# A change to a kernel

A Trainium2 kernel in raw Bass. Each change is traced through the code before it is run; then its result is given, and at the end why.

## The inputs

From the reference program:

~~~python
D_MODEL = 1024
BATCH = 1
SEQ = 256
DEPTH = 2
DEC_BATCH = 8
DEC_SEQ = 8
PAST_LEN = 1024
PAGE_SIZE = 128
N_A_LAYERS = DEPTH // 2
N_B_LAYERS = DEPTH - N_A_LAYERS
POOL_WINDOWS = (2, 4, 8, 16)
N_POOL_GROUPS = len(POOL_WINDOWS)
POOL_GROUP_DIM = D_MODEL // N_POOL_GROUPS
POOL_STATE = max(POOL_WINDOWS) - 1
N_HEADS = 16
HEAD_DIM = D_MODEL // N_HEADS
N_KV_HEADS = 4
HEADS_PER_KV = N_HEADS // N_KV_HEADS
CMP_BLOCK = 32
CMP_STRIDE = 16
CMP_HIDDEN = 2 * HEAD_DIM
SEL_BLOCK = 64
N_SEL = 16
WINDOW = 512
Q_BLOCK = 128
SEL_Q_BLOCK = 64
N_PAGED_SLOTS = 4
ROPE_THETA = 10000.0
SCALE = HEAD_DIM ** -0.5
N_GROUPS = 4
EXPERTS_PER_GROUP = 4
N_EXPERTS = N_GROUPS * EXPERTS_PER_GROUP
D_EXPERT = 512
TOP_K_INNER = 2
EPS = 1e-6
NEG = -1e30
TINY = 1e-30
BIG = 1e4
kernel_name = 'yoco_pool_nsa_hmoe_step'
~~~

The reference program's inputs, by name, type and shape:

~~~text
x_prompt: float32 [1, 256, 1024]
x_sample: float32 [8, 8, 1024]
state_pool: float32 [1, 8, 15, 1024]
cache_kv: float32 [80, 128, 4, 4, 64]
page_table: int32 [8, 8]
state_win: float32 [8, 512, 2, 4, 64]
norm_mix: float32 [2, 1024]
norm_ffn: float32 [2, 1024]
pool_w: float32 [1, 4, 256, 256]
pool_scale: float32 [1, 1024]
kv_norm: float32 [1024]
w_kv: float32 [1024, 1536]
k_norm: float32 [3, 64]
cmp_pe: float32 [2, 32, 64]
cmp_w1: float32 [2, 2048, 128]
cmp_b1: float32 [2, 128]
cmp_w2: float32 [2, 128, 64]
w_qg: float32 [1, 1024, 1072]
q_norm: float32 [1, 64]
w_o: float32 [1, 1024, 1024]
router_group: float32 [2, 1024, 4]
router_expert: float32 [2, 1024, 16]
w_gate_up: float32 [2, 16, 1024, 1024]
w_down: float32 [2, 16, 512, 1024]
~~~

## The kernel

This version passes the check below. Parts that the changes do not touch are left out, as marked.

~~~python
# ... lines 1 to 3 stand in the diff
F32 = mybir.dt.float32
F32R = mybir.dt.float32r
I32 = mybir.dt.int32
ALU = mybir.AluOpType
ACT = mybir.ActivationFunctionType
AX = mybir.AxisListType
P = 128
D = 1024
KD = D // P
SEQ, NSEQ, STEPS = 256, 8, 8
NEWTOK = NSEQ * STEPS
TOK = SEQ + NEWTOK
TILE_ROWS = (P, P, NEWTOK)
NT = len(TILE_ROWS)
PAST, PAGE = 1024, 128
NPAGE = PAST // PAGE
WIN = 512
# ... lines 21 to 24 left out
HD, NH, NKV = 64, 16, 4
# ... lines 26 to 31 left out
NSB = PAST // SELB + 1
NE, NG, EPG, FE = 16, 4, 4, 512
CAP = 64
# ... lines 35 to 38 left out
NCONST = {"C": 0, "CA": 0}
# ... lines 40 to 48 left out
ARENA = 45152
class Map:
    WKV, WQG = 0, 12288
# ... lines 52 to 54 left out
    QROPE = 31248
    XT2 = 35344
# ... lines 57 to 78 left out
    RAW = (25360, 40528)
    SEL = (19216, 34384)
    HIDB = 29456
    CV = HIDB + 2 * 256
    PC = CV + 2 * NKV * HD
    DIAG = PC + 2 * 64
# ... lines 85 to 92 stand in the diff
class Steps:
    def __init__(self, eng, sem, base=0):
        self.eng, self.sem, self.n, self.base = eng, sem, 0, base
    def add(self, ins):
        ins.then_inc(self.sem, 1)
        self.n += 1
        self.eng.wait_ge(self.sem, self.base + self.n)
def build(nc, I, O):
    with ExitStack() as ctx:
        def sb(name, shape, dtype=F32):
            return ctx.enter_context(nc.sbuf_tensor(name, shape, dtype))
        M = {}
        M["H"] = sb("residual", [P, NT, D])
        M["C"] = sb("constants", [P, NCONST["C"]])
        M["gT"] = sb("gainsT", [P, 5, KD])
        M["stat"] = sb("row_stats", [P, 64])
# ... lines 109 to 126 stand in the diff
        with weight_ring(nc, M, 1):
# ... lines 128 to 139 stand in the diff
def clear_sems(nc, M):
    nc.clear_and_free_semaphores(M["sems"])
    M["sems"] = []
    nc.all_engine_barrier()
def const(M, name, rows=P):
    table, at, w = CONST[name]
    return M[table][0:rows, at:at + w]
def row_sums(act, scratch, stat, src, summed, rooted, scaled):
    for i, rows in enumerate(TILE_ROWS):
        act.activation(scratch[0:rows, :], src[0:rows, i, :], ACT.Square,
                       accum_out=stat[0:rows, i:i + 1]).then_inc(summed, 1)
        act.wait_ge(summed, i + 1)
    act.wait_ge(scaled, 1)
    act.activation(stat[:, 8:8 + NT], stat[:, 4:4 + NT], ACT.Sqrt).then_inc(rooted, 1)
HIDDEN_FIRST = (2, 4, 6)
def pool_operands(M):
    A, at = M["A"], 6 * D
# ... lines 157 to 159 left out
    return A[:, 0:D], A[:, D:2 * D], A[:, 5 * D:6 * D], PM, PW
class Ahead:
    FREE = 10
    def __init__(self, nc, M):
        words = M["ring"][:, :, :, :].rearrange("p r a n -> p (r a n)")
        at = lambda unit, n: words[:, unit * 2 * D:unit * 2 * D + n]
        self.W1 = at(self.FREE + 4, 4096).rearrange("p (k h i n) -> p k h i n", k=2, h=2, i=8)
        self.RAW = [at(u, 4096).rearrange("p (g k n) -> p g k n", g=NPAGE, k=2) for u in (self.FREE + 2, self.FREE)]
# ... lines 168 to 189 stand in the diff
                    pe.wait_ge(self.copied, 2 * (s - 1) + kind + 1)
            n = NKV * NPAGE * (PAGE // CHUNK)
            at = M["ps"][6 + kind][:, 1 - half:1 - half + n].rearrange("p (g n c) -> p g n c", g=NKV, n=NPAGE)
            for i in range(4 * part, 4 * part + 4):
                rhs = self.RAW[s % 2][:, :, kind, i * 32:(i + 1) * 32].rearrange("p n (g c) -> p g n c", g=NKV)
# ... lines 195 to 198 left out
    def copy(self, nc, act, M, m, stage):
        act.wait_ge(self.hidden, m + 1)
        nc.scalar.copy(stage, M["ps"][6 + m % 2][:, 1:257]).then_inc(self.copied, 1)
    def store(self, sp, M, s, stage):
        sp.wait_ge(self.copied, 2 * s + 2)
        sp.dma_start(M["hidden_first"][s], stage).then_inc(self.stored, 16)
def pool_mixer(nc, I, O, M):
    A, H, XT, ps, ahead = M["A"], M["H"], M["XT"], M["ps"], M["ahead"]
# ... lines 207 to 214 stand in the diff
        sem = lambda n: new_sem(nc, M, n)
        x_in = [sem(f"x_landed{i}") for i in range(NT)]
        gain_in, scale_in, mats_in, weights_in, consts_in = (sem("pool_gain_landed"), sem("pool_scale_landed"),
                                                             sem("pool_mats_landed"), sem("pool_weights_landed"),
                                                             sem("constants_landed"))
        cleared, summed, scaled, rooted = sem("stats_cleared"), sem("pool_summed"), sem("pool_scaled"), sem("pool_rooted")
        chain, xn_ready = sem("pool_chain"), sem("pool_xn_ready")
        mixed, mix_copied = sem("pool_mixed"), sem("pool_mix_copied")
        projected, added, stored = sem("pool_projected"), sem("pool_added"), sem("pool_stored")
        block = ctx.enter_context(nc.Block())
        @block.sync
        def _(sp):
            sp.dma_start(M["pages"][:, :], I["page_ids"]).then_inc(ahead.pages_in, 16)
            for i, rows in enumerate(TILE_ROWS):
                src = I["x_prompt"][0, i * P:(i + 1) * P, :] if i < 2 else \
                    I["x_sample"].rearrange("b t d -> (b t) d")
                sp.dma_start(H[0:rows, i, :], src).then_inc(x_in[i], 16)
# ... lines 232 to 238 stand in the diff
            sp.dma_start(PW, I["pool_w"][0].rearrange("g (k p) n -> p g k n", p=P)).then_inc(weights_in, 16)
# ... lines 240 to 248 stand in the diff
            sp.dma_start(O["new_pool_prompt"][0, 0], XN[P - STATE:P, 1, :]).then_inc(stored, 16)
# ... lines 250 to 259 stand in the diff
                act.wait_ge(x_in[i], 16)
                act.activation(scratch[0:rows, :], H[0:rows, i, :], ACT.Square, accum_out=stat[0:rows, i:i + 1]).then_inc(summed, 1)
                act.wait_ge(summed, n + 1)
            act.wait_ge(scaled, 1)
            act.activation(stat[:, 8:8 + NT], stat[:, 4:4 + NT], ACT.Sqrt).then_inc(rooted, 1)
            for c in range(KD):
                act.wait_ge(mixed, c + 1)
                nc.scalar.copy(XT[:, c, :], ps[c % 2][:, 0:TOK]).then_inc(mix_copied, 1)
        @block.vector
        def _(dve):
            st = Steps(dve, chain)
            V = nc.vector
            V.memset(stat[:, :], 1.0).then_inc(cleared, 1)
# ... lines 273 to 276 left out
            dve.wait_ge(summed, 2)
# ... lines 278 to 294 left out
        def _(pe):
# ... lines 296 to 309 left out
            pe.wait_ge(weights_in, 16)
            pe.wait_ge(mix_copied, KD)
            for i, rows in enumerate(TILE_ROWS):
                for half in range(2):
# ... lines 314 to 316 left out
                    for g in (2 * half, 2 * half + 1):
                        for k in range(2):
                            last = pe.matmul(ps[2 + n % 4][0:rows, (g % 2) * GD:(g % 2 + 1) * GD],
                                             XT[:, 2 * g + k, i * P:i * P + rows], PW[:, g, k, :],
                                             start=(k == 0), stop=(k == 1))
                    last.then_inc(projected, 1)
            ahead.hide(nc, pe, M, 6, 8)
def row_rstd(nc, dve, st, stat, summed, scaled, rooted, width):
    dve.wait_ge(summed, NT)
    nc.vector.tensor_scalar(stat[:, 4:4 + NT], stat[:, 0:NT], 1.0 / width, EPS, ALU.mult, ALU.add)\
# ... lines 327 to 380 stand in the diff
PAIRS = NE // 2
UNITS = KD + NF
RING = 16
EARLY = 5
BATCH = 8
NBATCH = NE // BATCH
# ... lines 387 to 397 stand in the diff
        e, at, src = 2 * pair + j // 4, 2 * P * (j % 4), I["w_gate_up"]
    else:
        e, at, src = 2 * pair + j % 2, 2 * P * ((j - KD) // 2), I["w_down"]
    sp.dma_start(M["ring"][:, n % RING], src[layer][e, at:at + 2 * P, :].rearrange("(a p) n -> p a n", p=P))\
        .then_inc(M["unit_in"][n % RING], 16)
def ffn(nc, I, M, layer):
    with ExitStack() as ctx:
        def sb(name, shape, dtype=F32):
            return ctx.enter_context(nc.sbuf_tensor(f"ffn{layer}_{name}", shape, dtype))
        R = {
            "comb": sb("weights", [P, NT, NE]), "comb_over": sb("weights_over", [P, NT, NE]),
            "combp": sb("weight_parts", [P, NT, NE, 2], F32R), "member": sb("member", [P, NT, NE]),
            "rank": sb("rank", [P, NT, NE]), "list": sb("over_list", [1, 3 * NE]),
            "over": sb("over_ids", [1, MAXOVER + 1], I32),
# ... lines 412 to 418 stand in the diff
def ffn_front(nc, I, M, R, layer):
    H, XT, ps, stat, XP = M["H"], M["XT"], M["ps"], M["stat"], R["xp"]
    XN = M["A"][:, 0:NT * D].rearrange("p (i n) -> p i n", i=NT)
    scratch, square, gain = XN[:, 0, :], XN[:, 1, :], M["A"][:, 3 * D:4 * D]
    WR = M["A"][:, 4 * D:4 * D + KD * (NG + NE)].rearrange("p (k n) -> p k n", k=KD)
    STAGE = M["A"][:, 4352:4352 + 1024].rearrange("p (s k n) -> p s k n", s=2, k=2)
    ident, first, ahead = const(M, "ident"), const(M, "first"), M["ahead"]
    T = router_tables(R)
    with ExitStack() as ctx:
        sem = lambda n: new_sem(nc, M, f"front{layer}_" + n)
        gain_in, w_in, summed, scaled, rooted, chain = (sem("gain_landed"), sem("router_weights_landed"), sem("summed"),
                                                        sem("scaled"), sem("rooted"), sem("chain"))
        xn_ready, high, turned, by_dve, by_act = (sem("xn_ready"), sem("high_ready"), sem("turned"),
# ... lines 432 to 434 left out
        block = ctx.enter_context(nc.Block())
        @block.sync
        def _(sp):
            sp.dma_start(gain, I["norm_ffn"][layer:layer + 1, :].broadcast_to([P, D])).then_inc(gain_in, 16)
            for cols, name in ((slice(0, NG), "router_group"), (slice(NG, NG + NE), "router_expert")):
                sp.dma_start(WR[:, :, cols], I[name][layer].rearrange("(k p) n -> p k n", p=P)).then_inc(w_in, 16)
            if layer:
                for n in range(EARLY):
# ... lines 443 to 449 stand in the diff
            sp.dma_start(M["spill"], XT[:, :, :].rearrange("p k t -> p (k t)")).then_inc(spilled, 16)
            if layer == 0:
                ahead.store(sp, M, 1, STAGE[:, 1].rearrange("p k n -> p (k n)"))
                load_unit(sp, I, M, layer, ahead.FREE + 1)
                sp.wait_ge(ahead.stored, 32)
            sp.wait_ge(spilled, 16)
        @block.scalar
        def _(act):
            def square_rows(n, i):
                rows = TILE_ROWS[i]
                act.activation(scratch[0:rows], H[0:rows, i, :], ACT.Square, accum_out=stat[0:rows, i:i + 1]).then_inc(summed, 1)
                act.wait_ge(summed, n + 1)
            def copy_high(i):
                rows = TILE_ROWS[i]
                act.wait_ge(xn_ready, i + 1)
                nc.scalar.copy(XP[0:rows, 0, i, :], XN[0:rows, i, :]).then_inc(high, 1)
# ... lines 466 to 486 left out
        def _(pool):
            for i, rows in enumerate(TILE_ROWS[:-1]):
                pool.wait_ge(high, i + 1)
                nc.gpsimd.tensor_tensor(XP[0:rows, 1, i, :], XN[0:rows, i, :], XP[0:rows, 0, i, :].bitcast(F32), ALU.subtract)
# ... lines 491 to 550 left out
            V.tensor_tensor(WR, WR, M["gT"][:, (1, 4)[layer], :].unsqueeze(2).broadcast_to([P, KD, NG + NE]), ALU.mult)\
# ... lines 552 to 611 left out
    at, T = [0], {}
# ... lines 613 to 629 left out
def router_weights(nc, dve, M, R, exp_in, exp_out, ready, chain):
    V, T = nc.vector, router_tables(R)
    st = Steps(dve, chain)
# ... lines 633 to 670 left out
def reach(eng, sem, value):
    if value > 0:
        eng.wait_ge(sem, value)
def moe(nc, I, M, R, layer):
    H, ps, XP, RW = M["H"], M["ps"], R["xp"], M["ring"]
    ident, slots = const(M, "ident"), const(M, "slots")
    unit_in, used, early_hidden = M["unit_in"], M["unit_used"], M["ahead"]
    FH = FE // 2
    NM = 2 * NT
    with ExitStack() as ctx:
# ... lines 681 to 687 stand in the diff
        YP = sb("down_parts", [P, 2, 2, FE], F32R)
        WS = sb("slot_weight", [P, 2])
        sem = lambda n: new_sem(nc, M, f"moe{layer}_{n}")
# ... lines 691 to 695 left out
        block = ctx.enter_context(nc.Block())
# ... lines 697 to 705 left out
        def _(sp):
            if layer == 0:
                sp.wait_ge(early_hidden.hidden, 6)
                for n in range(early_hidden.FREE + 2, RING):
                    load_unit(sp, I, M, layer, n)
                early_hidden.store(sp, M, 2, early_hidden.last.rearrange("p k n -> p (k n)"))
                sp.wait_ge(early_hidden.stored, 48)
                load_unit(sp, I, M, layer, early_hidden.FREE)
# ... lines 714 to 719 stand in the diff
                n = KD * b + c
                if c == 0:
                    pe.wait_ge(sg, b + 1)
# ... lines 723 to 824 left out
        def _(act):
            A = nc.scalar
# ... lines 827 to 853 left out
            T = router_tables(R)
# ... lines 855 to 871 left out
        def _(dve):
# ... lines 873 to 915 left out
            add_sums(PAIRS - 1, 0, NM)
            dve.wait_ge(added, NM * PAIRS)
def moe_over(nc, I, M, R, layer):
    H, ps, comb, stat, gT, gi = M["H"], M["ps"], R["comb_over"], M["stat"], M["gT"], (1, 4)[layer]
    with ExitStack() as ctx:
# ... lines 921 to 926 stand in the diff
        XT, SIL, HDN = part(at, KD, TOK), part(at + KD * TOK, NF, TOK), part(at + (KD + NF) * TOK, NF, TOK)
        sem = lambda n: new_sem(nc, M, f"over{layer}_{n}")
# ... lines 929 to 931 left out
        DG, ident = part(at + (KD + 2 * NF) * TOK, NT, P), const(M, "ident")
        diag, wide, normed = sem("scales_on_diagonal"), sem("scales_spread"), sem("x_normed")
        block = ctx.enter_context(nc.Block())
        def over_list(eng, body, before=None):
# ... lines 936 to 944 left out
        def _(sp):
            def load_x():
                sp.dma_start(XT[:, :, :].rearrange("p k t -> p (k t)"), M["spill"]).then_inc(x_in, 16)
            def load(k, e):
                sp.wait_ge(turn, k + 1)
                sp.dma_start(GU[:, :, :], I["w_gate_up"][layer][bass.ds(e, 1)].rearrange("a (k p) n -> p (a k) n", p=P))\
                    .then_inc(w_in, 16)
                sp.dma_start(DN[:, :, :], I["w_down"][layer][bass.ds(e, 1)].rearrange("a (k p) n -> p (a k) n", p=P))\
                    .then_inc(w_in, 16)
            over_list(sp, load, load_x)
# ... lines 955 to 981 left out
        def _(act):
            def expert(k, e):
                for f in range(NF):
                    act.wait_ge(pair, k * NF + (f + 1))
                    act.activation(SIL[:, f, :], ps[2 * f][:, 0:TOK], ACT.Silu).then_inc(silu, 1)
            over_list(act, expert)
# ... lines 988 to 1014 left out
def store_result(nc, O, M):
    with ExitStack() as ctx:
        stored = new_sem(nc, M, "y_stored")
        block = ctx.enter_context(nc.Block())
        @block.sync
        def _(sp):
            for i, rows in enumerate(TILE_ROWS):
                dst = O["y_prompt"][0, i * P:(i + 1) * P, :] if i < 2 else O["y_sample"].rearrange("b t d -> (b t) d")
                sp.dma_start(dst, M["H"][0:rows, i, :]).then_inc(stored, 16)
            sp.wait_ge(stored, 16 * NT)
def view(M, at, *dims):
    n = 1
# ... lines 1027 to 1056 stand in the diff
    GAIN, SQ = view(M, Map.GAIN24, 24, HD), view(M, Map.SQ, 24, HD)
    t1, t2 = view(M, Map.ROT, 24, HD // 2), view(M, Map.ROT + 24 * HD // 2, 24, HD // 2)
    gates = M["gates"]
# ... lines 1060 to 1066 stand in the diff
    def place(i, m):
        n = i * NC + m
        return (ps[n % 8], slice(0, P)) if i < NT - 1 else (ps[4 + m // 2], slice(m % 2 * NEWTOK, m % 2 * NEWTOK + NEWTOK))
# ... lines 1070 to 1076 left out
    ident, stepsel, seqsel = const(M, "ident"), const(M, "stepsel", NEWTOK), const(M, "seqsel", NEWTOK)
    def query_pair(which, i, j, h):
        rows = TILE_ROWS[i]
        src, at = ((HEADS, 8), (QR, 0))[which]
# ... lines 1081 to 1083 left out
        rows = TILE_ROWS[i]
# ... lines 1085 to 1088 left out
        for which in range(2):
# ... lines 1090 to 1093 left out
    for which in range(2):
# ... lines 1095 to 1097 left out
    NB = len(batches)
    LATE = 10
    with ExitStack() as ctx:
        sem = lambda n: new_sem(nc, M, "proj_" + n)
        weights_in, gains_in = M["weights_in"], sem("gains_landed")
        product, copied, parts = sem("product_ready"), sem("product_copied"), sem("part_copied")
        squared, scaled, rooted = sem("squares_ready"), sem("mean_ready"), sem("root_ready")
# ... lines 1105 to 1113 stand in the diff
            sp.dma_start(O["new_win_sample"][:, 0:WIN - STEPS], I["state_win"][:, STEPS:WIN]).then_inc(stored, 16)
            W1 = view(M, Map.W1, 2, 2, 8, HID)
            CR = view(M, Map.CHUNKS, 2, 8 * NKV, 2, HD)
            for i in range(NT):
                if i == 2:
                    sp.wait_ge(turned, 1)
# ... lines 1120 to 1128 left out
                else:
# ... lines 1130 to 1135 left out
                    sp.wait_ge(copied, NT * NC)
                    sp.dma_start(O["new_kv_sample"].rearrange("b t s g d -> (b t) (s g d)"),
                                 KV[0:NEWTOK, i, :]).then_inc(stored, 16)
                    for b in range(NSEQ):
                        sp.dma_start(O["new_win_sample"][b, WIN - STEPS:WIN].rearrange("t s g d -> t (s g d)"),
# ... lines 1141 to 1150 stand in the diff
                        pe.wait_ge(copied, n - 7)
                    bank, _ = place(i, c)
                    for k in range(KD):
                        last = pe.matmul(bank[:, 0:w], T[:, k, i * P:(i + 1) * P], W[:, k, at:at + w],
                                         start=(k == 0), stop=(k == KD - 1))
                    last.then_inc(product, 1)
            pe.wait_ge(copied, 8)
            for m in range(0, NC, 2):
                for k in range(KD):
                    for x in range(2):
                        T, W, at, w = chunks[orders[NT - 1][m + x]]
# ... lines 1162 to 1165 left out
            for n, (srcs, w, dst) in enumerate(batches):
                if n == 0:
                    pe.wait_ge(copied, 2 * NC)
# ... lines 1169 to 1179 left out
            pe.wait_ge(copied, NT * NC)
# ... lines 1181 to 1189 left out
        def _(act):
            def square_heads(i, rows, flat):
                act.wait_ge(copied, i * NC + heads_from[i])
                act.wait_ge(parts, 2 * (i + 1))
                if i:
                    act.wait_ge(scaled, i)
                act.activation(SQ[0:rows].rearrange("p h d -> p (h d)"), flat, ACT.Square).then_inc(squared, 1)
# ... lines 1197 to 1202 stand in the diff
                         [(flat[:, KW:2 * KW], 0), (WN[0:rows, i, KW:2 * KW], KW)],
                         [(HEADS[0:rows, i, 8:16].rearrange("p (h g) d -> p g h d", g=2), 0)],
                         [(HEADS[0:rows, i, 16:24].rearrange("p (h g) d -> p g h d", g=2), 0)],
                         [(gates[0:rows, i, :], 0)]]
                for m, c in enumerate(orders[i]):
# ... lines 1208 to 1211 left out
                    for last, (dst, at) in zip((len(dests[c]) == 1, True), dests[c]):
# ... lines 1213 to 1216 left out
                        act.activation(dst, src, ACT.Copy, scale=stat[r, 12 + i:13 + i]).then_inc(copied if last else parts, 1)
                if heads_from[i] == NC:
                    square_heads(i, rows, flat)
            act.wait_ge(copied, NT * NC)
            act.activation(gates[:, :, :], gates[:, :, :], ACT.Sigmoid).then_inc(parts, 1)
            for n in list(range(LATE)) + list(range(LATE + 1, len(batches), 2)):
                act.wait_ge(turned, n + 1)
                copy_batch(n, True).then_inc(by_act, 1)
        @block.vector
# ... lines 1226 to 1232 stand in the diff
                st.add(V.tensor_reduce(stat[r, 16:40], SQ[r], AX.X, ALU.add))
                V.tensor_scalar(stat[r, 40:64], stat[r, 16:40], 1.0 / HD, EPS, ALU.mult, ALU.add).then_inc(scaled, 1)
                dve.wait_ge(rooted, i + 1)
                st.add(V.reciprocal(stat[r, 40:64], stat[r, 16:40]))
                x = HEADS[r, i]
                st.add(V.tensor_tensor(x, x, stat[r, 40:64].unsqueeze(2).broadcast_to([rows, 24, HD]), ALU.mult))
# ... lines 1239 to 1267 left out
        def _(pool):
            pool.wait_ge(turned, 1)
            nc.gpsimd.memset(view(M, Map.QBN, 4 * 2 * P), 0.0)
            nc.gpsimd.memset(view(M, Map.W2, 2 * 3 * HD), 0.0)
            nc.gpsimd.memset(view(M, Map.CVP, NKV * 3 * HD), 0.0)
            nc.gpsimd.memset(view(M, Map.VP, 2 * 2 * NKV * 3 * HD), 0.0).then_inc(zeroed, 1)
            pool.wait_ge(zeroed, 1)
            for i in range(2):
                nc.gpsimd.tensor_copy(VP[:, i, 0, :, HD:2 * HD], KV4[:, i, 3].rearrange("p (g d) -> p g d", g=NKV))
                nc.gpsimd.tensor_copy(VP[:, i, 1, :, HD:2 * HD], WN2[:, i, 1].rearrange("p (g d) -> p g d", g=NKV))
def page_id(sp, I, M, b, pg, name):
    return sp.value_load(M["pages"][0:1, bass.ds(b * NPAGE + pg, 1)], min_val=0, max_val=I[name].shape[0] - 1)
HIDDEN_HERE = tuple(b for b in range(NSEQ) if b not in HIDDEN_FIRST)
def load_raw_pages(sp, I, M, b, s):
    RAW = view(M, Map.RAW[s], NPAGE, 2 * 256)
    for pg in range(NPAGE):
        which = page_id(sp, I, M, b, pg, "pages_raw")
        sp.dma_start(RAW[:, pg], I["pages_raw"][bass.ds(which, 1)].rearrange("a p n -> p (a n)")).then_inc(M["raw_in"][s], 16)
def load_sequence(sp, I, M, b, s):
    W, S = view(M, Map.SEL[s] + NPAGE * 512, 4 * WIN), view(M, Map.SEL[s], NPAGE, 512)
# ... lines 1288 to 1291 left out
    for pg in range(NPAGE):
        which = page_id(sp, I, M, b, pg, "pages_sel")
# ... lines 1294 to 1296 left out
        half = slice(par * HD, (par + 1) * HD)
# ... lines 1298 to 1301 left out
def samples(nc, I, O, M):
    ps, OT = M["ps"], M["XT"]
# ... lines 1304 to 1309 left out
    RAW = [view(M, at, NPAGE, 2, 256) for at in Map.RAW]
    HIDB, GIVEN = view(M, Map.HIDB, 2, 256), view(M, Map.GIVEN, 2, 256)
    NB = NCS + 1
# ... lines 1313 to 1318 left out
    SEL = [view(M, at, NPAGE, 512) for at in Map.SEL]
# ... lines 1320 to 1323 left out
    PR, PT, DG = [view(M, at, NCOL) for at in Map.PROW], view(M, Map.PT, 14, P), view(M, Map.DIAG, 2, P)
# ... lines 1325 to 1330 left out
    ident, blockones, headsum, iota = const(M, "ident"), const(M, "blockones"), const(M, "headsum"), const(M, "iota")
# ... lines 1332 to 1336 left out
    with ExitStack() as ctx:
        sem = lambda n: new_sem(nc, M, "smp_" + n)
        w_in, rows_in, small_in = M["cmp_weights_in"], M["cmp_rows_in"], sem("small_landed")
        rturned, rcopied, placed, rhidden, biased = (sem("rows_turned"), sem("rows_copied"), sem("position_placed"),
                                                     sem("rows_hidden_ready"), sem("bias_ready"))
# ... lines 1342 to 1344 left out
        raw_in, sequence_in, given_in = M["raw_in"], M["sequence_in"], sem("given_landed")
        hidden, gelu, ck, cv, cv_out = (sem("hidden_ready"), sem("gelu_ready"), sem("ck_ready"), sem("cv_ready"),
                                        sem("cv_copied"))
        squared, ss, mean, root, ckt = (sem("ck_squared"), sem("ck_summed"), sem("mean_ready"), sem("root_ready"),
# ... lines 1349 to 1354 left out
        scaled, turned, copied, summed, own = (sem("scales_ready"), sem("probs_turned"), sem("turned_copied"),
# ... lines 1356 to 1360 left out
        oturned, out, chain, cleared = sem("out_turned"), sem("out_copied"), sem("chain"), sem("mask_ends_cleared")
        block = ctx.enter_context(nc.Block())
        ROUNDS = range(NSEQ + 2)
        @block.sync
        def _(sp):
            sp.dma_start(W2[:, :, HD:2 * HD], I["cmp_w2"].rearrange("k p n -> p k n")).then_inc(small_in, 16)
            sp.dma_start(PEC, I["cmp_pe"]).then_inc(small_in, 16)
            sp.dma_start(B1, I["cmp_b1T"]).then_inc(small_in, 16)
            sp.dma_start(KG[:, :], I["k_gainT"]).then_inc(small_in, 16)
            def load_given(sp, s):
                if s:
                    sp.wait_ge(gelu, 2 * HIDDEN_FIRST[s - 1] + 2)
                sp.dma_start(GIVEN.rearrange("p k n -> p (k n)"), M["hidden_first"][s]).then_inc(given_in, 16)
            sp.wait_ge(M["rows_stored"], 16 * (4 + NSEQ))
            load_raw_pages(sp, I, M, 0, 0)
            load_sequence(sp, I, M, 0, 0)
            sp.wait_ge(rturned, 2)
            load_raw_pages(sp, I, M, 1, 1)
            load_sequence(sp, I, M, 1, 1)
            load_given(sp, 0)
            for i in range(2, NSEQ):
                if i < len(HIDDEN_HERE):
                    sp.wait_ge(hidden, 2 * i - 2)
                    load_raw_pages(sp, I, M, HIDDEN_HERE[i], i % 2)
                sp.wait_ge(summed, i - 1)
                load_sequence(sp, I, M, i, i % 2)
                if i in HIDDEN_FIRST[:-1]:
                    load_given(sp, HIDDEN_FIRST.index(i) + 1)
        @block.gpsimd
        def _(pool):
            for b in range(NSEQ):
                if b >= 2:
                    pool.wait_ge(cscore, b - 1)
                queries_of(nc, QSN, QBN, b, b % 2, qbn)
                if b >= 2:
                    pool.wait_ge(score, 4 * (b - 1))
                queries_of(nc, QSR, QBR, b, b % 2, qbr)
            pool.wait_ge(qbr, 4 * NSEQ)
            pool.wait_ge(hidden, 2 * len(HIDDEN_HERE))
            nc.gpsimd.memset(PCM[:, :, :, NCP:], 0.0).then_inc(padded, 1)
        @block.tensor
        def _(pe):
            def turn_rows():
                pe.wait_ge(rows_in, 64)
                for kind in range(2):
                    for i in range(8):
                        for g in range(NKV):
                            last = pe.transpose(ps[kind][:, (i * NKV + g) * NCH:(i * NKV + g + 1) * NCH],
                                                CR[0:NCH, kind, i * NKV + g].rearrange("c r d -> c (r d)"),
                                                ident[0:NCH, 0:NCH])
                    last.then_inc(rturned, 1)
# ... lines 1412 to 1628 left out
        def _(act):
            A = nc.scalar
# ... lines 1631 to 1662 left out
            def softmax(b):
                s = b % 2
                act.wait_ge(negmax, b + 1)
                for n, dst, src, br in ((5, slice(WCOL, NCOL), ps[2][:, 0:WIN], 1),
# ... lines 1667 to 1669 left out
                    act.activation(PR[s][:, dst], src, ACT.Exp, bias=sm[:, s, br:br + 1], scale=SCALE,
                                   accum_out=sm[:, s, n:n + 1]).then_inc(expd, 1)
# ... lines 1672 to 1869 left out
def attend_prompt(nc, I, M):
    ps, OT, H, gates = M["ps"], M["XT"], M["H"], M["gates"]
# ... lines 1872 to 1877 left out
    DG = view(M, Map.PP + 8 * SEQ + 4 * NH * CHUNK + 128, 1, 4, P)
    sm = view(M, Map.SMALL, 2, 16)
    causal = const(M, "causal").rearrange("p (t k) -> p t k", t=2)
    ident = const(M, "ident")
    WO = view(M, Map.WO, KD, D)
# ... lines 1883 to 1891 left out
        sem = lambda n: new_sem(nc, M, "attp_" + n)
        score, masked, negmax, expd, scaled = (sem("scores_ready"), sem("scores_masked"), sem("negmax_ready"),
                                               sem("exp_ready"), sem("scales_ready"))
        turned, copied, summed, out, chain = (sem("probs_turned"), sem("turned_copied"), sem("values_summed"),
                                              sem("out_copied"), sem("chain"))
        product, shifted, added = sem("out_product_ready"), sem("out_product_shifted"), sem("out_product_added")
        block = ctx.enter_context(nc.Block())
        @block.sync
        def _(sp):
            sp.dma_start(WO, I["w_o"][0].rearrange("(k p) n -> p k n", p=P)).then_inc(wo_in, 16)
# ... lines 1902 to 2053 left out
            def add(src, tile, rows, half):
                hv = H[0:rows, tile, half * 512:(half + 1) * 512]
                V.tensor_tensor(hv, src, hv, ALU.add).then_inc(added, 1)
# ... lines 2057 to 2083 left out
        table, at, w = CONST[name]
# ... lines 2085 to 2109 left out
    half = HD // 2
# ... lines 2111 to 2154 left out
    pages = x["cache_kv"]
# ... lines 2156 to 2166 left out
    feed, I, O = {}, {}, {}
# ... lines 2168 to 2170 left out
        I[name] = nc.dram_tensor(f"in_{name}", a.shape, mybir.dt.from_np(a.dtype), kind="ExternalInput").ap()
# ... lines 2172 to 2176 left out
~~~

## The check

Each version is built for the chip and then run in the instruction-level simulator with its race detector on. The run must end, and the outputs must be finite and agree with the reference within bounds. A version can fail by a data race, a semaphore race, a deadlock, NaN or inf, wrong values, a read of memory that it has not written, or a refusal by the build. The simulator fills memory that was never written with NaN and refuses most reads of bytes that still belong to an earlier tile. The race detector takes semaphore waits and drains, with what follows from them, as order. Queue order serves between TensorE's matmuls and transposes, except in the row-tile case below; on another engine it does not order a compute instruction's write after an earlier compute instruction's read, whatever the distance. It also counts as data races, when nothing orders them, two engines on one PSUM bank and 32-partition quadrant, reads included; two matmuls from different row tiles of one tiling mode into one bank and quadrant; and two Pool instructions in which different Q7 cores both read or both write the same 16 partitions, the cores being counted from each operand's start partition. A wait on an engine's compute instruction covers its earlier compute instructions. Most reads of SBUF or PSUM bytes last written under another tensor's name are refused, padding included.

## Change 1, to the kernel above

~~~diff
--- before.py
+++ after.py
@@ -1,3 +1,4 @@
+import math
 from contextlib import ExitStack, contextmanager
 import concourse.bass as bass
 from concourse import mybir
@@ -85,8 +86,9 @@
     PT = DIAG + 2 * P
     PROW = (QBR + 512, PT + 14 * P)
     CHUNKS = 34384
+    UPPER = 34384
     GIVEN = 44640
-    WO = 33664
+    WO = 34384
     PTC = HEADS
     PTP = PTC + 2 * NKV * P + NKV * HD
     PP = 25088
@@ -109,18 +111,21 @@
         M["gates"] = sb("gates", [P, NT, 3 * NH])
         M["pages"] = sb("page_ids", [1, NSEQ * NPAGE], I32)
         M["kgain"] = sb("compressed_key_gain", [P, 1])
+        M["arena"] = sb("arena", [P, KD * TOK + Map.UPPER])
         M["sems"] = []
         M["ps"] = [ctx.enter_context(nc.psum_tensor(f"bank{i}", [P, 512], F32)) for i in range(8)]
         M["spill"] = nc.dram_tensor("ffn_input_T", [P, KD * TOK], F32, kind="Internal").ap()
         M["hidden_first"] = nc.dram_tensor("hidden_first", [len(HIDDEN_FIRST), P, 512], F32, kind="Internal").ap()
+        M["kv_in"] = [nc.alloc_semaphore(f"key_value_weights_landed{c}") for c in range(3)]
         with weight_ring(nc, M, 0):
             M["ahead"] = Ahead(nc, M)
-            with region(nc, M, "a", 12800):
+            with region(nc, M, "a", RING * 2 * D, 11776):
                 pool_mixer(nc, I, O, M)
             ffn(nc, I, M, 0)
         clear_sems(nc, M)
-        with region(nc, M, "b", ARENA), nc.sbuf_tensor("attention_constants", [P, NCONST["CA"]], F32) as CA:
+        with region(nc, M, "b", 0, ARENA - Map.UPPER), nc.sbuf_tensor("attention_constants", [P, NCONST["CA"]], F32) as CA:
             M["CA"] = CA
+            M["sems"] += M["kv_in"]
             M["wo_in"] = new_sem(nc, M, "w_o_landed")
             stage_attention(nc, I, O, M)
         clear_sems(nc, M)
@@ -128,12 +133,15 @@
             ffn(nc, I, M, 1)
         store_result(nc, O, M)
 @contextmanager
-def region(nc, M, tag, words):
-    with nc.sbuf_tensor("modelT_" + tag, [P, KD, TOK], F32) as XT, \
-            nc.sbuf_tensor("arena_" + tag, [P, words], F32) as A:
-        M["XT"], M["A"] = XT, A
+def region(nc, M, tag, at, words):
+    M["XT"] = piece(M, at, P, KD, TOK)
+    with nc.sbuf_tensor("upper_" + tag, [P, words], F32) as M["A"]:
         yield
-        del M["XT"], M["A"]
+    del M["XT"], M["A"]
+def piece(M, at, *dims):
+    v = M["arena"][0:dims[0], at:at + math.prod(dims[1:])]
+    names = "abc"[:len(dims) - 1]
+    return v.rearrange(f"p ({' '.join(names)}) -> p {' '.join(names)}", **dict(zip(names, dims[1:])))
 def new_sem(nc, M, name):
     M["sems"].append(nc.alloc_semaphore(name))
     return M["sems"][-1]
@@ -168,22 +176,25 @@
         self.last = at(self.FREE, 512).rearrange("p (k n) -> p k n", k=2)
         self.pages_in = new_sem(nc, M, "page_ids_landed")
         self.w_in = [new_sem(nc, M, f"ahead_weights_landed{k}") for k in range(2)]
-        self.raw_in = [new_sem(nc, M, f"ahead_pages_landed{s}") for s in range(2)]
+        self.raw_in = [new_sem(nc, M, f"ahead_pages_landed{s}") for s in range(len(HIDDEN_FIRST))]
+        self.odd_in = new_sem(nc, M, "ahead_odd_pages_landed")
         self.hidden, self.copied = new_sem(nc, M, "ahead_hidden_ready"), new_sem(nc, M, "ahead_hidden_copied")
         self.stored = new_sem(nc, M, "ahead_hidden_stored")
     def load_weights(self, sp, I, kind):
         sp.dma_start(self.W1[:, kind].rearrange("p h i n -> p (h i n)"), I["cmp_w1_rows"][kind]).then_inc(self.w_in[kind], 16)
-    def load_pages(self, sp, I, M, s):
-        for pg in range(NPAGE):
-            which = page_id(sp, I, M, HIDDEN_FIRST[s], pg, "pages_raw")
-            sp.dma_start(self.RAW[s % 2][:, pg], I["pages_raw"][bass.ds(which, 1)].rearrange("a p n -> p (a n)"))\
-                .then_inc(self.raw_in[s % 2], 16)
+    def load_pages(self, eng, I, M, s, pages, landed):
+        for pg in pages:
+            which = page_id(eng, I, M, HIDDEN_FIRST[s], pg, "pages_raw")
+            eng.dma_start(self.RAW[s % 2][:, pg], I["pages_raw"][bass.ds(which, 1)].rearrange("a p n -> p (a n)"))\
+                .then_inc(landed, 16)
     def hide(self, nc, pe, M, lo, hi):
         for q in range(lo, hi):
             s, kind, half, part = q // 8, q // 4 % 2, q // 2 % 2, q % 2
             if q % 4 == 0:
                 if kind == 0:
-                    pe.wait_ge(self.raw_in[s % 2], 16 * NPAGE * (s // 2 + 1))
+                    pe.wait_ge(self.raw_in[s], 16 * (NPAGE if s else NPAGE // 2))
+                    if s == 0:
+                        pe.wait_ge(self.odd_in, 16 * (NPAGE // 2))
                 if s == 0:
                     pe.wait_ge(self.w_in[kind], 16)
                 else:
@@ -207,8 +218,7 @@
     gain, pscale, SP, PM, PW = pool_operands(M)
     XN = A[:, 2 * D:5 * D].rearrange("p (i n) -> p i n", i=NT)
     at = 6 * D + NPOOL * NPM + NPOOL * 2 * GD
-    scratch = A[:, at:at + D]
-    prod = A[:, at + D:at + 2 * D]
+    scratch, prod = XN[:, 0, :], A[:, at:at + D]
     stat = M["stat"]
     S = STATE * NSEQ
     with ExitStack() as ctx:
@@ -232,7 +242,7 @@
             ahead.load_weights(sp, I, 0)
             sp.dma_start(gain, I["norm_mix"][0:1, :].broadcast_to([P, D])).then_inc(gain_in, 16)
             sp.wait_ge(ahead.pages_in, 16)
-            ahead.load_pages(sp, I, M, 0)
+            ahead.load_pages(sp, I, M, 0, range(0, NPAGE, 2), ahead.raw_in[0])
             sp.dma_start(PM, I["pool_mats"]).then_inc(mats_in, 16)
             sp.dma_start(SP[0:S, :], I["state_pool"][0].rearrange("b r d -> (b r) d")).then_inc(mats_in, 16)
             ahead.load_weights(sp, I, 1)
@@ -240,9 +250,7 @@
             sp.dma_start(pscale, I["pool_scale"][0:1, :].broadcast_to([P, D])).then_inc(scale_in, 16)
             sp.dma_start(M["C"][:, :], I["consts"]).then_inc(consts_in, 16)
             sp.dma_start(M["gT"][:, :, :], I["gainsT"]).then_inc(consts_in, 16)
-            ahead.load_pages(sp, I, M, 1)
-            for n in range(ahead.FREE):
-                load_unit(sp, I, M, 0, n)
+            ahead.load_pages(sp, I, M, 1, range(NPAGE), ahead.raw_in[1])
             sp.dma_start(O["new_pool_sample"][0, :, 0:STATE - STEPS, :],
                          I["state_pool"][0, :, STEPS:STATE, :]).then_inc(stored, 16)
             sp.wait_ge(xn_ready, NT)
@@ -250,10 +258,14 @@
             for b in range(NSEQ):
                 sp.dma_start(O["new_pool_sample"][0, b, STATE - STEPS:STATE, :],
                              XN[b * STEPS:(b + 1) * STEPS, 2, :]).then_inc(stored, 16)
+            for n in range(ahead.FREE):
+                load_unit(sp, I, M, 0, n)
             sp.wait_ge(stored, 16 * (2 + NSEQ))
             sp.wait_ge(consts_in, 32)
         @block.scalar
         def _(act):
+            act.wait_ge(ahead.pages_in, 16)
+            ahead.load_pages(act, I, M, 0, range(1, NPAGE, 2), ahead.odd_in)
             act.wait_ge(cleared, 1)
             for n, i in enumerate((0, 2)):
                 rows = TILE_ROWS[i]
@@ -327,54 +339,6 @@
         .then_inc(scaled, 1)
     dve.wait_ge(rooted, 1)
     st.add(nc.vector.reciprocal(stat[:, 12:12 + NT], stat[:, 8:8 + NT]))
-def norm_transpose(nc, I, M, tag, targets):
-    H, ps, stat, gT = M["H"], M["ps"], M["stat"], M["gT"]
-    scratch = M["A"][:, 31248:31248 + D]
-    ident = const(M, "ident")
-    with ExitStack() as ctx:
-        sem = lambda n: new_sem(nc, M, tag + n)
-        summed, scaled, rooted, chain = sem("_summed"), sem("_scaled"), sem("_rooted"), sem("_chain")
-        turned, copied = sem("_turned"), sem("_copied")
-        consts_in = sem("_constants_landed")
-        block = ctx.enter_context(nc.Block())
-        @block.sync
-        def _(sp):
-            sp.dma_start(M["CA"][:, :], I["attention_consts"]).then_inc(consts_in, 16)
-            load_projections(sp, I, M)
-            sp.wait_ge(consts_in, 16)
-        @block.scalar
-        def _(act):
-            row_sums(act, scratch, stat, H, summed, rooted, scaled)
-        @block.vector
-        def _(dve):
-            st = Steps(dve, chain)
-            n = 0
-            for i, rows in enumerate(TILE_ROWS):
-                for half in range(2):
-                    dve.wait_ge(turned, n + 1)
-                    for gi, T in targets:
-                        last = nc.vector.tensor_tensor(
-                            T[:, 4 * half:4 * half + 4, i * P:i * P + rows],
-                            ps[n % 4][:, 0:4 * rows].rearrange("p (k t) -> p k t", k=4),
-                            gT[:, gi, 4 * half:4 * half + 4].unsqueeze(2).broadcast_to([P, 4, rows]), ALU.mult)
-                    last.then_inc(copied, 1)
-                    n += 1
-            row_rstd(nc, dve, st, stat, summed, scaled, rooted, D)
-            st.add(nc.vector.tensor_copy(stat[NEWTOK:P, 14:15], stat[0:NEWTOK, 14:15]))
-            dve.wait_ge(copied, n)
-        @block.tensor
-        def _(pe):
-            n = 0
-            for i, rows in enumerate(TILE_ROWS):
-                for half in range(2):
-                    if n >= 4:
-                        pe.wait_ge(copied, n - 3)
-                    for k in range(4):
-                        c = 4 * half + k
-                        last = pe.transpose(ps[n % 4][:, k * rows:(k + 1) * rows],
-                                            H[0:rows, i, c * P:(c + 1) * P], ident[0:rows, 0:rows])
-                    last.then_inc(turned, 1)
-                    n += 1
 MAXOVER = min(NE, 2 * TOK // (CAP + 1))
 NF = FE // P
 ROUTE = 420
@@ -387,11 +351,11 @@
 BP = BATCH // 2
 @contextmanager
 def weight_ring(nc, M, layer):
-    with nc.sbuf_tensor(f"weight_ring{layer}", [P, RING, 2, D], F32) as M["ring"]:
-        M["unit_in"] = [new_sem(nc, M, f"ffn{layer}_unit_landed{n}") for n in range(RING)]
-        M["unit_used"] = new_sem(nc, M, f"ffn{layer}_unit_used")
-        yield
-        del M["ring"]
+    M["ring"] = piece(M, 0, P, RING, 2, D)
+    M["unit_in"] = [new_sem(nc, M, f"ffn{layer}_unit_landed{n}") for n in range(RING)]
+    M["unit_used"] = new_sem(nc, M, f"ffn{layer}_unit_used")
+    yield
+    del M["ring"]
 def load_unit(sp, I, M, layer, n):
     pair, j = divmod(n, UNITS)
     if j < KD:
@@ -412,7 +376,7 @@
             "xp": sb("x_parts", [P, 2, NT, D], F32R),
             "route": sb("route", [P, ROUTE]), "total": sb("expert_totals", [1, NE]),
         }
-        with region(nc, M, f"f{layer}", 5376):
+        with region(nc, M, f"f{layer}", RING * 2 * D, 5376):
             ffn_front(nc, I, M, R, layer)
         moe(nc, I, M, R, layer)
         moe_over(nc, I, M, R, layer)
@@ -443,7 +407,7 @@
                     load_unit(sp, I, M, layer, n)
             else:
                 sp.wait_ge(ahead.hidden, 2)
-                ahead.load_pages(sp, I, M, 2)
+                ahead.load_pages(sp, I, M, 2, range(NPAGE), ahead.raw_in[2])
                 ahead.store(sp, M, 0, STAGE[:, 0].rearrange("p k n -> p (k n)"))
             sp.wait_ge(by_dve, NT)
             sp.wait_ge(by_act, NT)
@@ -681,7 +645,7 @@
         def sb(name, shape, dtype=F32):
             return ctx.enter_context(nc.sbuf_tensor(f"moe{layer}_{name}", shape, dtype))
         SG = sb("gather", [P, NT, BATCH * CAP], F32R)
-        XS = sb("gatheredT", [P, KD, BATCH * CAP])
+        XS = piece(M, RING * 2 * D, P, KD, BATCH * CAP)
         SIL, HR = sb("silu", [P, 2, FH]), sb("hidden", [P, 2, FH])
         HT = sb("hiddenT", [P, 2, 2, P])
         ST = sb("scatter", [P, TOK], F32R)
@@ -714,6 +678,13 @@
             for n in range(EARLY if layer else RING, UNITS * PAIRS):
                 reach(sp, used, n - RING + 1)
                 load_unit(sp, I, M, layer, n)
+            if layer == 0:
+                words = RW[:, :, :, :].rearrange("p r a n -> p (r a n)")
+                for c in range(3):
+                    at = KD * TOK + Map.WKV + c * 4096
+                    sp.wait_ge(used, UNITS * (PAIRS - 1) + max(0, (at + 4095) // (2 * D) - 3))
+                    sp.dma_start(words[:, at:at + 4096].rearrange("p (k n) -> p k n", k=KD),
+                                 I["w_kv"].rearrange("(k p) n -> p k n", p=P)[:, :, c * 512:(c + 1) * 512]).then_inc(M["kv_in"][c], 16)
         @block.tensor
         def _(pe):
             def gather(b, c):
@@ -921,6 +892,7 @@
         words = M["ring"][:, :, :, :].rearrange("p r a n -> p (r a n)")
         def part(at, *dims):
             n = dims[0] * dims[1]
+            at += KD * TOK + Map.WQG
             return words[:, at:at + n].rearrange("p (k n) -> p k n", k=dims[0])
         GU, DN = part(0, KD, 2 * FE), part(KD * 2 * FE, NF, D)
         at = KD * 2 * FE + NF * D
@@ -1027,30 +999,27 @@
     for d in dims:
         n *= d
     names = "abcd"[:len(dims)]
-    v = M["A"][:, at:at + n]
+    if at < Map.UPPER:
+        assert at + n <= Map.UPPER
+        v = M["arena"][:, KD * TOK + at:KD * TOK + at + n]
+    else:
+        v = M["A"][:, at - Map.UPPER:at - Map.UPPER + n]
     if len(dims) == 1:
         return v
     return v.rearrange(f"p ({' '.join(names)}) -> p {' '.join(names)}", **dict(zip(names, dims)))
 def stage_attention(nc, I, O, M):
-    M["weights_in"] = [new_sem(nc, M, f"projection_weights_landed{c}") for c in range(5)]
+    M["weights_in"] = M["kv_in"] + [new_sem(nc, M, f"projection_weights_landed{c}") for c in range(2)]
     M["rows_stored"] = new_sem(nc, M, "projection_rows_stored")
     M["cmp_weights_in"], M["cmp_rows_in"] = new_sem(nc, M, "compression_weights_landed"), new_sem(nc, M, "chunk_rows_landed")
     M["raw_in"] = [new_sem(nc, M, f"raw_pages_landed{s}") for s in range(2)]
     M["sequence_in"] = [new_sem(nc, M, f"sequence_landed{s}") for s in range(2)]
-    norm_transpose(nc, I, M, "mix1", [(2, M["XT"]), (3, view(M, Map.XT2, KD, TOK))])
     project(nc, I, O, M)
     samples(nc, I, O, M)
     attend_prompt(nc, I, M)
-def load_projections(sp, I, M):
-    WKV, WQG = view(M, Map.WKV, KD, 6 * NKV * HD), view(M, Map.WQG, KD, NH * HD + 3 * NH)
-    for W, name, width in ((WKV, I["w_kv"], 6 * NKV * HD), (WQG, I["w_qg"][0], NH * HD + 3 * NH)):
-        for at in range(0, width - width % 512, 512):
-            end = at + 512 if width - at - 512 >= 512 else width
-            sp.dma_start(W[:, :, at:end], name.rearrange("(k p) n -> p k n", p=P)[:, :, at:end])\
-                .then_inc(M["weights_in"][at // 512 + (3 if W is WQG else 0)], 16)
 def project(nc, I, O, M):
     XT, XT2, ps, stat = M["XT"], view(M, Map.XT2, KD, TOK), M["ps"], M["stat"]
-    WKV, WQG = view(M, Map.WKV, KD, 6 * NKV * HD), view(M, Map.WQG, KD, NH * HD + 3 * NH)
+    WKV, WQG = view(M, Map.WKV, 3, KD, 2 * NKV * HD), view(M, Map.WQG, KD, NH * HD + 3 * NH)
+    H, gT, scratch = M["H"], M["gT"], view(M, Map.QROPE, D)
     HEADS = view(M, Map.HEADS, NT, 24, HD)
     KV, WN = view(M, Map.KVROWS, NT, 4 * NKV * HD), view(M, Map.WINROWS, NT, 2 * NKV * HD)
     QR = view(M, Map.QROPE, NT, NH, HD)
@@ -1060,7 +1029,7 @@
     cos = const(M, "cos").rearrange("p (i d) -> p i d", i=NT)
     sin = const(M, "sin").rearrange("p (i d) -> p i d", i=NT)
     KW = NKV * HD
-    chunks = [(XT2, WKV, 0, 512), (XT2, WKV, 512, 512), (XT2, WKV, 1024, 512),
+    chunks = [(XT2, WKV[:, 0], 0, 512), (XT2, WKV[:, 1], 0, 512), (XT2, WKV[:, 2], 0, 512),
               (XT, WQG, 0, 512), (XT, WQG, 512, 512), (XT, WQG, 1024, 3 * NH)]
     NC = len(chunks)
     orders = [range(NC)] * (NT - 1) + [(1, 2, 3, 4, 0, 5)]
@@ -1105,9 +1074,16 @@
         chain, roped, kv_stored, stored = sem("chain"), sem("rows_roped"), sem("prompt_rows_stored"), M["rows_stored"]
         turned, by_dve, by_act = sem("batch_turned"), sem("batch_copied_by_dve"), sem("batch_copied_by_act")
         zeroed, gl, gsum = sem("zeroed"), sem("gate_rows_spread"), sem("gates_summed")
+        summed, mean, root, scale_in = sem("row_squares_summed"), sem("row_means"), sem("row_roots"), sem("row_scales_ready")
+        x_turned, kv_copied, q_copied, consts_in = (sem("rows_turned"), sem("rows_copied_for_keys"),
+                                                    sem("rows_copied_for_queries"), sem("attention_constants_landed"))
         block = ctx.enter_context(nc.Block())
         @block.sync
         def _(sp):
+            for c, (at, end) in enumerate(((0, 512), (512, NH * HD + 3 * NH))):
+                sp.dma_start(WQG[:, :, at:end], I["w_qg"][0].rearrange("(k p) n -> p k n", p=P)[:, :, at:end])\
+                    .then_inc(weights_in[3 + c], 16)
+            sp.dma_start(M["CA"][:, :], I["attention_consts"]).then_inc(consts_in, 16)
             for lo, hi, src in ((0, 4, I["k_norm"][1:2, :]), (4, 8, I["k_norm"][2:3, :]), (8, 24, I["q_norm"][0:1, :])):
                 sp.dma_start(GAIN[:, lo:hi, :], src.unsqueeze(1).broadcast_to([1, hi - lo, HD])
                              .broadcast_to([P, hi - lo, HD])).then_inc(gains_in, 16)
@@ -1141,10 +1117,31 @@
                                      WN[b * STEPS:(b + 1) * STEPS, i, :]).then_inc(stored, 16)
         @block.tensor
         def _(pe):
+            def turn_rows(i):
+                rows = TILE_ROWS[i]
+                for half in range(2):
+                    m = 2 * i + half
+                    if m >= 4:
+                        pe.wait_ge(kv_copied, m - 3)
+                        pe.wait_ge(q_copied, m - 3)
+                    for k in range(4):
+                        c = 4 * half + k
+                        last = pe.transpose(ps[4 + m % 4][:, k * rows:(k + 1) * rows],
+                                            H[0:rows, i, c * P:(c + 1) * P], ident[0:rows, 0:rows])
+                    last.then_inc(x_turned, 1)
+            turn_rows(0)
+            turn_rows(1)
             for i in range(NT - 1):
                 for c in orders[i]:
                     T, W, at, w = chunks[c]
                     n = i * NC + c
+                    if n == 1:
+                        turn_rows(2)
+                    if c == 0:
+                        pe.wait_ge(kv_copied, 2 * i + 2)
+                    if i == 0 and c == 3:
+                        pe.wait_ge(kv_copied, 2 * NT)
+                        pe.wait_ge(q_copied, 2 * NT)
                     if i == 0 and c < NC - 1:
                         pe.wait_ge(weights_in[c], 16)
                     if n >= 8:
@@ -1197,6 +1194,12 @@
                 act.wait_ge(scaled, i + 1)
                 act.activation(stat[0:rows, 16:40], stat[0:rows, 40:64], ACT.Sqrt).then_inc(rooted, 1)
             for i, rows in enumerate(TILE_ROWS):
+                act.activation(scratch[0:rows, :], H[0:rows, i, :], ACT.Square, accum_out=stat[0:rows, i:i + 1]).then_inc(summed, 1)
+                act.wait_ge(summed, i + 1)
+            act.wait_ge(mean, 1)
+            act.activation(stat[:, 8:8 + NT], stat[:, 4:4 + NT], ACT.Sqrt).then_inc(root, 1)
+            act.wait_ge(scale_in, 1)
+            for i, rows in enumerate(TILE_ROWS):
                 flat = HEADS[0:rows, i].rearrange("p h d -> p (h d)")
                 dests = [[(KV[0:rows, i, 0:512], 0)],
                          [(flat[:, 0:KW], 0), (KV[0:rows, i, 3 * KW:4 * KW], KW)],
@@ -1226,7 +1229,24 @@
         def _(dve):
             V = nc.vector
             st = Steps(dve, chain)
+            def copy_rows(m, T, gi, done):
+                i, half = divmod(m, 2)
+                rows = TILE_ROWS[i]
+                dve.wait_ge(x_turned, m + 1)
+                V.tensor_tensor(T[:, 4 * half:4 * half + 4, i * P:i * P + rows],
+                                ps[4 + m % 4][:, 0:4 * rows].rearrange("p (k t) -> p k t", k=4),
+                                gT[:, gi, 4 * half:4 * half + 4].unsqueeze(2).broadcast_to([P, 4, rows]), ALU.mult).then_inc(done, 1)
+            for m in range(4):
+                copy_rows(m, XT2, 3, kv_copied)
+            row_rstd(nc, dve, st, stat, summed, mean, root, D)
+            V.tensor_copy(stat[NEWTOK:P, 14:15], stat[0:NEWTOK, 14:15]).then_inc(scale_in, 1)
+            for m in range(4):
+                copy_rows(m, XT, 2, q_copied)
+            for m in range(4, 2 * NT):
+                copy_rows(m, XT2, 3, kv_copied)
+                copy_rows(m, XT, 2, q_copied)
             dve.wait_ge(gains_in, 48)
+            dve.wait_ge(consts_in, 16)
             for i, rows in enumerate(TILE_ROWS):
                 r = slice(0, rows)
                 dve.wait_ge(squared, i + 1)
~~~

### Trace

1. The hunks, in order.
- Import of `math`.
- `Map`: `UPPER = 34384`; `WO` moves from 33664 to 34384.
- `build`: a persistent `arena` of `KD*TOK + UPPER` = 2560 + 34384 = 36944 words; `kv_in` semaphores allocated outside `M["sems"]`, appended in region b; region a upper 11776 words, region b 45152 − 34384 = 10768.
- `region`, `piece`: `XT` becomes a view of `arena`; `A` is only the upper tensor.
- `Ahead`: three `raw_in`, new `odd_in`; `load_pages` takes engine, pages, semaphore; `hide` waits change.
- `pool_mixer`: `scratch` is `XN[:, 0, :]`; even pages on SP, odd pages on ACT; `load_unit` loop moves after the XN stores.
- `norm_transpose` removed.
- `weight_ring`: ring is arena words 0..32768.
- `ffn`: `XT` at 32768; `load_pages` for s = 2 uses `raw_in[2]`.
- `moe`: `XS` at arena 32768; three `w_kv` loads into ring words in layer 0.
- `moe_over`: `part` offset by 2560 + 12288.
- `view` splits at `UPPER`; `load_projections` removed.
- `project`: new loads, transposes into banks 4..7, row sums, copies and eight semaphores.

2. Do the views fit? `XS` takes 8 × 512 = 4096 words, 32768..36864 ≤ 36944. `XT` at 32768 ends at 35328. In region b, `RAW[0]` 25360 + 4096 and `SEL[0]` window 23312 + 2048 = 25360 stay below 34384. `QR` is 3 × 16 × 64 = 3072 words, 31248..34320 ≤ 34384. `WO` 34384 + 8192 = 42576, `XT2` 35344 + 2560, and `GIVEN` 44640 + 512 = 45152 all sit in the upper tensor. Map lines 52 to 54 and 57 to 78 are left out, so the assert on other views cannot be tested. Region a: 11776 = 12800 − 1024, the dropped scratch. In `moe_over`, `at` = 8192 + 4096 = 12288; then 2560 + 1280 + 1280 + 384 gives 17792; plus 14848 is 32640 ≤ 32768. It starts above the `w_kv` words 2560..14848.

3. Space. Region b holds 36944 + 10768 = 47712 words, equal to the earlier 2560 + 45152. In `moe`, arena 36944 replaces ring 32768 + `XS` 4096 = 36864, growth 320 bytes. Region a and f: 36944 replaces 32768 + 2560, growth 6464 bytes, less 4096 bytes in region a. The `NCONST` sizes are left out, so the total cannot be formed.

4. Ahead pages. SP issues 4 even pages on `raw_in[0]` (64), ACT 4 odd pages on `odd_in` (64); PE waits for 64 on each, the full count. ACT's `value_load` follows `act.wait_ge(ahead.pages_in, 16)`. For s = 1 and 2 the wait is 128 on a private semaphore. ACT is an HWDGE queue, so a plain copy is legal there.

5. `scratch = XN[:, 0, :]`. ACT writes it for tiles 0 and 2, each followed by `act.wait_ge(summed, n + 1)`. DVE has `dve.wait_ge(summed, 2)` at line 277; the XN writes need the reciprocal root, which follows it. Lines 273 to 276 and 278 to 294 are left out, so DVE's own work on tile 1 is not traced.

6. `XS` over `XT`, and names. `ffn_front` ends with `sp.wait_ge(spilled, 16)` before `moe` writes `XS`. The ring, `XT`, `XS` and lower views all carry the name `arena`, so `w_kv` written in `moe` is read in `project` under the same name. `XT2`, `WO`, `RAW[1]` are written in `upper_b` before use. The moved `load_unit` loop loads units 0..9, words 0..20480, below the `Ahead` words at unit 10; it now follows `sp.wait_ge(xn_ready, NT)`, on which no earlier PE work of the block depends through these units.

7. The `w_kv` loads against ring reads. `UNITS` = 12, 96 units, the last pair is 84..95 in slots 4..15; units 80..83 hold slots 0..3. From `reach(sp, used, n - RING + 1)`, unit u is free at `used` ≥ u + 1.
- c = 0: words 2560..6655, slots 1..3, last slot 6655 // 2048 = 3, wait 84: frees unit 83.
- c = 1: 6656..10751, last slot 5 (unit 85), wait 84 + 2 = 86.
- c = 2: 10752..14847, last slot 7 (unit 87), wait 84 + 4 = 88.
Each wait matches the last unit in its slots. The earlier unit loads are covered through PE's waits on `unit_in`. The increments of `used` are left out; the reach formula implies it counts in unit order up to at least 80, and the last pair's increments are not printed.

8. `kv_in` lifetime. The DMAs may be in flight across the first `clear_sems`, which does not clear `kv_in`. Their words are touched by neither `moe_over` nor the new `XT` (0..2560). PE waits `weights_in[c]` ≥ 16 for c = 0..2 before the first read, and the second clear follows. `WQG` lands at 14848 onward, after the barrier in `clear_sems`.

9. Banks in `project`. Transposes m = 0..3 use banks 4..7. PE order: n = 0 waits `kv_copied` 2, writes bank 0; at n = 1 `turn_rows(2)` writes banks 4 and 5 after `kv_copied` and `q_copied` reach 1 and 2, covering both DVE reads. At c = 3 PE waits both for 6, so the products n = 4..7 into banks 4..7 follow every copy. ACT reads bank 0 while DVE reads 4..7: no shared bank. For i = 1, `kv_copied` 4 is long met.

10. Deadlock? DVE: four kv copies need `x_turned` 4, given without waits. `row_rstd` needs `summed` 3 from ACT, which waits on nothing earlier; `mean`, `root`, `scale_in` follow. `q_copied` 1, 2 release m = 4, 5; `x_turned` reaches 6; both counters reach 6. No cycle.

11. Statistics and scratch. ACT reads `stat[r, 12 + i]` after `scale_in`, which rides the copy after the waited reciprocal. `scratch` in `QROPE` is later written by DVE after `squared`, behind the row sums. The copy from partitions 0..63 to 64..127 has one input and starts on quadrant edges.

12. Waits lost with `norm_transpose`. `sp.wait_ge(consts_in, 16)` and the block end made `CA` visible to all engines. Now only DVE waits, before the rope loop that reads `cos` and `sin`. The early transposes read `ident`; `ffn_front` uses it before `CA` exists, so it is in table `C`. `stepsel` and `seqsel` are used in lines left out; on PE `seqsel` comes after `copied` waits and batch work on roped heads, whose waits on `roped` are not printed. The `w_kv` chunk layout `(k n)` matches `WKV[:, c]` of shape 3, 8, 512.

13. Weighing. No fault shows in the printed lines. The riskiest new access is the `w_kv` write into ring slots 1..7, closed by `sp.wait_ge(used, UNITS * (PAIRS - 1) + ...)`. Residual risks are space, the `CA` readers and `scratch` in unprinted lines. A pass is forecast.

Verdict before the run: it passes the check (chance of passing: 66 in 100).

### Result

The version passed the check. It also gave the right result on a Trainium2 chip.

## Why change 1 passed

A near version read memory that it had not written, or went out of bounds:

~~~text
RuntimeError: Attempt to read data for sbuf tensor arena_b (id: 37) accessed memory that's potentially conflicting with
  - weight_ring0 (line 349, 
~~~

From that version to this one (the hunks that bear on the fault; 5 others are left out):

~~~diff
--- before.py
+++ after.py
@@ -110,4 +112,5 @@
         M["pages"] = sb("page_ids", [1, NSEQ * NPAGE], I32)
         M["kgain"] = sb("compressed_key_gain", [P, 1])
+        M["arena"] = sb("arena", [P, KD * TOK + Map.UPPER])
         M["sems"] = []
         M["ps"] = [ctx.enter_context(nc.psum_tensor(f"bank{i}", [P, 512], F32)) for i in range(8)]
@@ -117,9 +120,9 @@
         with weight_ring(nc, M, 0):
             M["ahead"] = Ahead(nc, M)
-            with region(nc, M, "a", 12800):
+            with region(nc, M, "a", RING * 2 * D, 11776):
                 pool_mixer(nc, I, O, M)
             ffn(nc, I, M, 0)
         clear_sems(nc, M)
-        with region(nc, M, "b", ARENA), nc.sbuf_tensor("attention_constants", [P, NCONST["CA"]], F32) as CA:
+        with region(nc, M, "b", 0, ARENA - Map.UPPER), nc.sbuf_tensor("attention_constants", [P, NCONST["CA"]], F32) as CA:
             M["CA"] = CA
             M["sems"] += M["kv_in"]
@@ -131,10 +134,13 @@
         store_result(nc, O, M)
 @contextmanager
-def region(nc, M, tag, words):
-    with nc.sbuf_tensor("modelT_" + tag, [P, KD, TOK], F32) as XT, \
-            nc.sbuf_tensor("arena_" + tag, [P, words], F32) as A:
-        M["XT"], M["A"] = XT, A
+def region(nc, M, tag, at, words):
+    M["XT"] = piece(M, at, P, KD, TOK)
+    with nc.sbuf_tensor("upper_" + tag, [P, words], F32) as M["A"]:
         yield
-        del M["XT"], M["A"]
+    del M["XT"], M["A"]
+def piece(M, at, *dims):
+    v = M["arena"][0:dims[0], at:at + math.prod(dims[1:])]
+    names = "abc"[:len(dims) - 1]
+    return v.rearrange(f"p ({' '.join(names)}) -> p {' '.join(names)}", **dict(zip(names, dims[1:])))
 def new_sem(nc, M, name):
     M["sems"].append(nc.alloc_semaphore(name))
@@ -347,9 +352,9 @@
 @contextmanager
 def weight_ring(nc, M, layer):
-    with nc.sbuf_tensor(f"weight_ring{layer}", [P, RING, 2, D], F32) as M["ring"]:
-        M["unit_in"] = [new_sem(nc, M, f"ffn{layer}_unit_landed{n}") for n in range(RING)]
-        M["unit_used"] = new_sem(nc, M, f"ffn{layer}_unit_used")
-        yield
-        del M["ring"]
+    M["ring"] = piece(M, 0, P, RING, 2, D)
+    M["unit_in"] = [new_sem(nc, M, f"ffn{layer}_unit_landed{n}") for n in range(RING)]
+    M["unit_used"] = new_sem(nc, M, f"ffn{layer}_unit_used")
+    yield
+    del M["ring"]
 def load_unit(sp, I, M, layer, n):
     pair, j = divmod(n, UNITS)
@@ -995,5 +1000,9 @@
         n *= d
     names = "abcd"[:len(dims)]
-    v = M["A"][:, at:at + n]
+    if at < Map.UPPER:
+        assert at + n <= Map.UPPER
+        v = M["arena"][:, KD * TOK + at:KD * TOK + at + n]
+    else:
+        v = M["A"][:, at - Map.UPPER:at - Map.UPPER + n]
     if len(dims) == 1:
         return v
~~~

The weakest place is the hand-over of `w_kv` from `moe` to `project`. Layer 0 loads it through `words = RW[...]` into ring words 2560..14847, and `project` reads it through `view(M, Map.WKV, 3, KD, 2 * NKV * HD)`. The deciding rule comes from the check and its message: most reads of bytes last written under another tensor's name are refused.

In the near version the ring was `nc.sbuf_tensor(f"weight_ring{layer}", ...)`, while `view` read `M["A"]`, allocated as `"arena_" + tag`. The bytes were written as `weight_ring0` and read as `arena_b`, the two tensors in the message. The printed part of the message names no instruction; the reader is likely the first matmul on `WKV[:, 0]`. In the original kernel `load_projections` wrote `WKV` under `arena_b` itself.

Here `M["ring"] = piece(M, 0, P, RING, 2, D)` and `v = M["arena"][:, KD * TOK + at:KD * TOK + at + n]` both slice the one tensor `arena`, allocated for the whole kernel. `Map.WKV` = 0 maps to word 2560, where the load begins. Order comes from `sp.wait_ge(used, ...)` at 84, 86, 88 before the loads and `pe.wait_ge(weights_in[c], 16)` before the reads. The near version on a chip: not run.

The trace in hindsight. Step 6 decided it: `w_kv` is written and read under the name `arena`. Step 13 ranked the ordering of the ring write above this naming risk, which is the one the near version hit. Steps 5, 7, 11 and 12 rested partly on left-out lines: DVE's handling of tile 1, the increments of `used`, the `QROPE` writes and the `CA` readers. Steps 2 and 3 could not test the `view` assert or form the space total. The pass settles the space, the assert and these orderings for the checker; the chip run gave right values.

To carry over. When a load is moved into an earlier phase so that its data outlives that phase's buffer, check that the writer and the later reader slice the same allocated tensor at the same word offset, not two tensors that happen to share addresses.
